# A change to a kernel

A Trainium2 kernel in Tile. Each change is traced through the code before it is run; then its result is given, and at the end why.

## The inputs

From the reference program:

~~~python
D_MODEL = 1024
BATCH = 1
SEQ = 256
DEPTH = 2
HEAD_DIM = 64
ROPE_DIM = HEAD_DIM // 4
ROPE_THETA = 500000.0
NORM_EPS = 1e-6
Q_BLOCK = 128
SCALE = HEAD_DIM ** -0.5
NEG = -1e30
FORCE = 1e9
NSA_HEADS = 5
CMP_BLOCK = 32
CMP_STRIDE = 16
CMP_HIDDEN = 128
SLC_BLOCK = 64
SLC_TOPN = 16
WIN = 512
DSA_HEADS = 5
IDX_HEADS = 8
IDX_DIM = 32
IDX_ROPE_DIM = IDX_DIM // 4
DSA_TOPK_MAX = 256
DIL_PAIRS = ((128, 1), (512, 4), (2048, 16))
DIL_HEADS_PER_GROUP = 2
DIL_HEADS = len(DIL_PAIRS) * DIL_HEADS_PER_GROUP
DIL_KEYS = DIL_PAIRS[0][0] // DIL_PAIRS[0][1] + 1
D_MIX = (NSA_HEADS + DSA_HEADS + DIL_HEADS) * HEAD_DIM
D_FF = 2816
CONV_WIDTH = 3
IN_SPLITS = (
    NSA_HEADS * HEAD_DIM,
    HEAD_DIM, HEAD_DIM,
    HEAD_DIM, HEAD_DIM,
    HEAD_DIM, HEAD_DIM,
    3 * NSA_HEADS,
    DSA_HEADS * HEAD_DIM, HEAD_DIM, HEAD_DIM,
    IDX_HEADS * IDX_DIM, IDX_DIM, IDX_HEADS,
    DIL_HEADS * HEAD_DIM, DIL_HEADS * HEAD_DIM, DIL_HEADS * HEAD_DIM,
)
def setup_inputs(seed: int = 0) -> dict:
    key = jax.random.key(seed)
    ks = jax.random.split(key, 13)
    nrm = lambda k, shape, scale: jax.random.normal(k, shape, jnp.float32) * scale
    return {
        'x': nrm(ks[0], (BATCH, SEQ, D_MODEL), 1.0),
        'norm1_g': 1.0 + nrm(ks[1], (DEPTH, D_MODEL), 0.01),
        'w_in': nrm(ks[2], (DEPTH, D_MODEL, D_IN), D_MODEL ** -0.5),
        'cmp_pos': nrm(ks[3], (DEPTH, 2, CMP_BLOCK, HEAD_DIM), 0.02),
        'cmp_w1': nrm(ks[4], (DEPTH, 2, CMP_BLOCK * HEAD_DIM, CMP_HIDDEN), (CMP_BLOCK * HEAD_DIM) ** -0.5),
        'cmp_w2': nrm(ks[5], (DEPTH, 2, CMP_HIDDEN, HEAD_DIM), CMP_HIDDEN ** -0.5),
        'w_out': nrm(ks[6], (DEPTH, D_MIX, D_MODEL), D_MIX ** -0.5),
        'norm2_g': 1.0 + nrm(ks[7], (DEPTH, D_MODEL), 0.01),
        'w_up': nrm(ks[8], (DEPTH, D_MODEL, 2 * D_FF), D_MODEL ** -0.5),
        'conv_w': nrm(ks[9], (DEPTH, CONV_WIDTH, D_FF), CONV_WIDTH ** -0.5),
        'conv_b': nrm(ks[10], (DEPTH, D_FF), 0.01),
        'w_down': nrm(ks[11], (DEPTH, D_FF, D_MODEL), D_FF ** -0.5),
        'final_g': 1.0 + nrm(ks[12], (D_MODEL,), 0.01),
    }
def setup_inputs(seed=0):
    import zlib
    import numpy as np
    out = dict(_drawn_inputs(seed))
    spreads = {}
    factors = {'norm1_g': 2.968, 'cmp_pos': 7.3, 'norm2_g': 3.979, 'conv_b': 5.569, 'final_g': 5.769}
    for name, (base, spread) in spreads.items():
        noise = np.random.default_rng([zlib.crc32(name.encode()), seed]).standard_normal(out[name].shape)
        drawn = base * np.exp(spread * noise) if base else spread * noise
        out[name] = __import__('jax').numpy.asarray(drawn.astype(out[name].dtype))
    for name, factor in factors.items():
        out[name] = (out[name] * factor).astype(out[name].dtype)
    return out
~~~

## The kernel

This version passes the check below. Parts that the changes do not touch are left out, as marked.

~~~python
import math
from contextlib import ExitStack, nullcontext
from functools import partial
from itertools import chain, zip_longest
import numpy as np
import concourse.bass as bass
import concourse.tile as tile
from concourse import mybir
from concourse._compat import with_exitstack
F32 = mybir.dt.float32
FR = mybir.dt.float32r
BF = mybir.dt.bfloat16
AF = mybir.ActivationFunctionType
OP = mybir.AluOpType
AX = mybir.AxisListType
L = 256
D = 1024
DEPTH = 2
DFF = 2816
NEG = -1e30
GONE = -3e38
LAG = 3
AHEAD = 5
NST, NHL = 5, 8
EPS = 1e-6
C_TAB, C_CB, C_M01, C_BLK, C_SEL, C_CAUS = 0, 96, 128, 160, 168, 184
CONSTS_W = C_CAUS + 128
B_CAUS, B_DIL = 0, 256
P_N2, P_CB, P_POS, P_CW = 0, 16, 60, 124
PARAMS_W = P_CW + 132
PIECES = ((0, 384), (384, 336), (1103, 360), (719, 384), (1463, 384), (1847, 384), (2231, 384))
W_IN = {c: sum(n for _, n in PIECES[:j]) for j, (c, n) in enumerate(PIECES)}
GROUPS = ((0, 1), (2, 3), (4,), (5, 6), (7,))
CONSTB_W = B_DIL + 6 * 128
def shape_constants():
    def rope(rot):
        inv = 1.0 / (500000.0 ** (np.arange(0, rot, 2, dtype=np.float32) / np.float32(rot)))
        ang = np.arange(L, dtype=np.float32)[:, None] * inv[None, :].astype(np.float32)
        c, s = np.cos(ang).astype(np.float32), np.sin(ang).astype(np.float32)
        return np.concatenate([c, c], 1), np.concatenate([s, -s], 1)
    ch, sh = rope(16)
    ci, si = rope(8)
    tab = np.concatenate([ch, sh, ci, si], 1).reshape(2, 128, 48).transpose(1, 0, 2)
    f = np.zeros((128, CONSTS_W), np.float32)
    f[:, C_SEL:C_SEL + 16] = (np.arange(128)[:, None] % 32) == np.arange(16)[None, :]
    f[:, C_TAB:C_TAB + 96] = tab.reshape(128, 96)
    t = np.arange(L).reshape(2, 128).T
    n = np.arange(16)
    ok = (16 * n[None, None, :] + 31 <= t[:, :, None]) & (n < 15)[None, None, :]
    f[:, C_CB:C_CB + 32] = np.where(ok, 0.0, -NEG).reshape(128, 32)
    f[:, C_M01:C_M01 + 32] = ok.reshape(128, 32)
    f[:80, C_BLK:C_BLK + 5] = (np.arange(80)[:, None] // 16) == np.arange(5)[None, :]
    d = np.arange(128)[:, None] - np.arange(128)[None, :]
    f[:, C_CAUS:C_CAUS + 128] = np.where(d >= 0, 0.0, NEG)
    b = np.zeros((128, CONSTB_W), np.float32)
    b[:, B_CAUS + 128:B_CAUS + 256] = np.where(d >= 0, 0.0, -NEG)
    for g, r in enumerate((1, 4, 16)):
        off = (d % r == 0) & (d + 128 <= 128 * r)
        diag = (d % r == 0) & (d >= 0)
        b[:, B_DIL + g * 256:B_DIL + g * 256 + 128] = np.where(off, 0.0, -NEG)
        b[:, B_DIL + g * 256 + 128:B_DIL + g * 256 + 256] = np.where(diag, 0.0, -NEG)
    import ml_dtypes
    return np.eye(128, dtype=np.float32), f, b.astype(ml_dtypes.bfloat16)
@with_exitstack
def trunk(ctx, tc, x, w_in, cmp_w1, cmp_w2, w_out, w_up, w_down, final_g, gains, params, eye, consts_f, consts_b, out):
    nc = tc.nc
    V, S, G, PE = nc.vector, nc.scalar, nc.gpsimd, nc.tensor
    keep = ctx.enter_context(tc.tile_pool(name="keep", bufs=1))
    wst = ctx.enter_context(tc.tile_pool(name="wst", bufs=1))
    act = ctx.enter_context(tc.tile_pool(name="act", bufs=1))
    def banks(es, *layout):
        pools = {r: es.enter_context(tc.tile_pool(name="ps_" + r, bufs=n, space=bass.MemoryType.PSUM,
                                                  reuse_waits="tile")) for r, n in layout}
        return lambda r: pools[r].tile([128, 512], F32, name="b" + r, tag=r)
    turn = [0]
    def evac(o, i):
        turn[0] += 1
        if turn[0] % 2:
            S.copy(o, i)
        else:
            V.tensor_copy(o, i)
    xr = keep.tile([128, 2, D], F32, name="xr")
    ident = keep.tile([128, 128], F32, name="ident")
    cola = keep.tile([128, 16], F32, name="cola")
    nc.sync.dma_start(xr[:, 0, 0:512], x[0, 0:128, 0:512])
    nc.scalar.dma_start(xr[:, 1, 0:512], x[0, 128:256, 0:512])
    nc.sync.dma_start(ident, eye)
    nc.scalar.dma_start(cola, gains)
    zero = keep.tile([128, 256], BF, name="zero")
    V.memset(zero, 0.0)
    warm = keep.tile([128, 2], F32, name="warm")
    V.memset(warm, 0.0)
    S.activation(warm, warm, AF.Exp)
    cf = keep.tile([128, CONSTS_W], F32, name="cf")
    cb = keep.tile([128, CONSTB_W], BF, name="cb")
    tab = cf[:, C_TAB:C_TAB + 96].rearrange("p (t c) -> p t c", t=2)
    cbias = cf[:, C_CB:C_CB + 32].rearrange("p (t n) -> p t n", t=2)
    cm01 = cf[:, C_M01:C_M01 + 32].rearrange("p (t n) -> p t n", t=2)
# ... lines 99 to 103 left out
    neghalf = keep.tile([128, 2], F32, name="neghalf")
    V.memset(neghalf, -0.5)
    cols = keep.tile([128, PARAMS_W], F32, name="cols")
# ... lines 107 to 109 left out
    def after(ins):
        return tc.issue_after(ins) if ins else nullcontext()
    def weight(src, a, n, then=None, behind=(None, None)):
        st = wst.tile([128, 1024], F32, name="st", tag="st", bufs=NST)
        hl = wst.tile([128, 2048], FR, name="hl", tag="hl", bufs=NHL)
# ... lines 115 to 124 left out
    def piece(w, o, p, n):
        return w[o:o + p * n].rearrange("(p n) -> p n", n=n)
    def w_in_chunk(i, c0, n, then=(None,) * 4, behind=(None, None)):
        w = piece(w_in[i], W_IN[c0] * D, 4 * 128, 2 * n)
        return [weight(w[h * 128:(h + 1) * 128], 2, n, then[h], behind) for h in range(4)]
    def rms(ss, name):
        ms = keep.tile([128, 2], F32, name=name + "m", tag="ms", bufs=2)
        r = keep.tile([128, 2], F32, name=name, tag="rstd", bufs=2)
        G.tensor_add(ms, ss[:, :, 0], ss[:, :, 1])
        G.tensor_scalar(ms, ms, 1.0 / D, EPS, op0=OP.mult, op1=OP.add)
        G.tensor_tensor(r, ms, neghalf, op=OP.pow)
        return r
    def sumsq(ss, t, n):
        junk = keep.tile([128, 512], BF, name="junk", tag="junk", bufs=1)
        return S.activation(junk, xr[:, t, n * 512:(n + 1) * 512], AF.Square, accum_out=ss[:, t, n:n + 1])
    def new_ssq():
        return keep.tile([128, 2, 2], F32, name="ssq", tag="ssq", bufs=2)
# ... lines 142 to 154 left out
    def act_half():
        z = act.tile([128, 4, 2, L], FR, name="ahl", tag="ahl", bufs=3)
        return z[:, :, 0, :], z[:, :, 1, :], z
    def act_pair():
        return tuple(zip(act_half(), act_half()))
    def mm3(b, ahi, alo, whi, wlo, first, last):
        PE.matmul(b, ahi, whi, start=first, stop=False)
        PE.matmul(b, ahi, wlo, start=False, stop=False)
        return PE.matmul(b, alo, whi, start=False, stop=last)
    for i in range(DEPTH):
        with ExitStack() as es:
# ... lines 166 to 169 left out
            pj = es.enter_context(tc.tile_pool(name="pj", bufs=1, reuse_waits="tile"))
            tmp = es.enter_context(tc.tile_pool(name="tmp", bufs=2, reuse_waits="tile"))
            w2 = pj.tile([128, 2, 64], F32, name="w2")
            first, squares = None, [None, None]
            if i == 0:
                def idle(n):
                    b = bank("d")
                    for j in range(n):
                        PE.matmul(b[:, :256], zero[:, 0:128], zero, start=j == 0, stop=j == n - 1)
                idle(16)
                def other_half():
                    for t in range(2):
                        nc.sync.dma_start(xr[:, t, 512:D], x[0, t * 128:(t + 1) * 128, 512:D])
# ... lines 183 to 190 left out
            rs8, rs16, rsh = (pj.tile([128, 2], F32, name=f"rs{j}") for j in range(3))
            def second_half(behind):
                with after(behind):
                    for k0 in (4, 6):
                        last = transposed(bank, xr, gain1[0], hhi, hlo, k0, 2, role="so"[k0 // 2 - 2])
                for t in range(2):
                    with after(last[0].ins):
                        squares[0] = sumsq(ssq, t, 0).ins
                    junk = pj.tile([128, 512], BF, name="junkv", tag="selb")
                    xs = xr[:, t, 512:D]
                    with after(last[1].ins):
                        squares[1] = V.scalar_tensor_tensor(junk, xs, 1.0, xs, op0=OP.mult, op1=OP.mult,
                                                            accum_out=ssq[:, t, 1:2]).ins
            def scales():
                nonlocal rstd
                rstd = rms(ssq, "rstd")
                for r, f in ((rs8, -0.125), (rs16, 0.0625), (rsh, 0.5)):
                    last = G.tensor_scalar(r, rstd, f, None, op0=OP.mult)
                with after(last.ins):
                    if i == 0:
                        nc.gpsimd.dma_start(cols, params)
                    nc.gpsimd.dma_start(w2, cmp_w2[i].rearrange("h (c d) -> h c d", c=2))
                    if i == 0:
                        nc.gpsimd.dma_start(cb, consts_b)
            def project(c0, n, done, wh=None, behind=(None, None), role="d"):
                wh = wh or w_in_chunk(i, c0, n, behind=behind)
                bs = [bank(role), bank(role)]
                for half in range(4):
                    for t in range(2):
                        for k in range(2):
                            kk = half * 2 + k
                            q = slice(t * 128, (t + 1) * 128)
                            newest[0] = mm3(bs[t][:, :n], hhi[kk // 4][:, kk % 4, q], hlo[kk // 4][:, kk % 4, q],
                                wh[half][0][:, k, :], wh[half][1][:, k, :], kk == 0, kk == 7)
                        yield
                for t in range(2):
                    f = done(t, bs[t])
                    if f:
                        later.append([LAG + t, f])
                yield
            dense, later, newest = [], [], [None]
            def fill(n=1000):
                while n and (dense or later):
                    n -= 1
                    for e in later:
                        e[0] -= 1
                    while later and later[0][0] <= 0:
                        later.pop(0)[1]()
                    while dense:
                        try:
                            next(dense[0])
                            break
                        except StopIteration:
                            dense.pop(0)
            def a_put(o, b, r, t):
                S.activation(o, b, AF.Copy, scale=r[:, t:t + 1])
            def v_put(o, b, r, t):
                V.tensor_scalar(o, b, r[:, t:t + 1], None, op0=OP.mult)
            def rope(src, dst, hw, t, e=None, twice=False):
# ... lines 250 to 256 left out
                p = tmp.tile(n, F32, name="rp", tag="rp")
                q = tmp.tile(n, F32, name="rq", tag="rq")
# ... lines 259 to 267 left out
            def heads(ap, nh, d=64):
                return ap.rearrange("p (h d) -> p h d", h=nh, d=d)
            def turned(ins):
                b = bank("t")
                for j, src in enumerate(ins):
                    PE.transpose(b[:, j * 128:(j + 1) * 128], src, ident)
                return heads(b, 4, 128)[:, :len(ins), :]
            def scores(groups, qk):
                bs = [bank("s") for _ in groups]
                for j in range(max(map(len, groups))):
                    for b, segs in zip(bs, groups):
                        for t, h, o, nk in segs[j:j + 1]:
                            qa, ka = qk(t, h, nk)
                            PE.matmul(b[:, o:o + nk], qa, ka, start=True, stop=True)
                return bs
            def softmax_group(b, P, segs, mask, nm, den, col):
                for t, h, o, nk in segs:
                    c = slice(col(t, h), col(t, h) + 1)
                    V.tensor_tensor_reduce(P[:, o:o + nk], b[:, o:o + nk], mask(t, h), 1.0, 3e38, op0=OP.add,
                                           op1=OP.min, accum_out=nm[:, c])
                    S.activation(P[:, o:o + nk], P[:, o:o + nk], AF.Exp, bias=nm[:, c], scale=-1.0,
                                 accum_out=den[:, c])
            def split(o, src):
                S.copy(o[0], src)
                V.tensor_sub(o[1], src, o[0].bitcast(F32))
            def turn_P(P, n, tag="T"):
                b = bank("t")
                for j in range(n):
                    PE.transpose(b[:, j * 128:(j + 1) * 128], P[:, j * 128:(j + 1) * 128], ident)
                T = tmp.tile([128, 4, 128], F32, name="T", tag=tag, bufs={"T": 4, "P": 5}[tag])
                evac(T[:, :n, :], heads(b, 4, 128)[:, :n, :])
                return T
            def in_a_row(todo):
                last = None
                for product in chain(*zip_longest(*todo)):
                    if product:
                        with after(last):
                            last = product().ins
            def values_t(parts, acc):
                todo = [[], []]
                for segs, T in parts:
                    for t, hs, o, nb in runs_of(segs):
                        for j in range(nb):
                            todo[hs[0] % 2].append((t, hs, T[:, o // 128 + j:o // 128 + nb * len(hs):nb, :], j, nb))
                def product(t, hs, mv, j, nb):
                    c, p = hs[0] // 2, 64 - 64 * (hs[0] % 2)
                    return PE.matmul(acc[c // 2][p:p + 64, c % 2:c % 2 + len(hs), t, :], vv[:, 2, j, :], mv,
                                     start=t == 1 and j == 0, stop=t == 0)
                for z in todo:
                    z.sort(key=lambda r: len(r[1]) < 2)
                in_a_row([[partial(product, *r) for r in z] for z in todo[::-1]])
            G5 = [[(1, 0, 0, 256), (1, 2, 256, 256)], [(1, 1, 0, 256), (1, 3, 256, 256)],
                  [(1, 4, 0, 256), (0, 0, 256, 128), (0, 2, 384, 128)],
                  [(0, 1, 0, 128), (0, 3, 128, 128), (0, 4, 256, 128)]]
            def slot(t, h):
                return (h // 2, h % 2) if h < 4 or t else (2, 1)
            def pairs(src, t):
                o = 256 if t else 192
                return [src[:, 0:128], src[:, 128:256], src[:, o:o + 128]]
            def runs_of(segs):
                r = []
                for t, h, o, nk in segs:
                    if r and r[-1][0] == t and r[-1][1][0] // 4 == h // 4:
                        r[-1][1].append(h)
                    else:
                        r.append((t, [h], o, nk // 128))
                return r
            m0 = act_half()[:2]
            vv = pj.tile([128, 3, 2, 64], F32, name="vv")
            PI = pj.tile([128, 2, 360], F32, name="PI")
            def put_i(t, b):
                a_put(PI[:, t, 64:352], b[:, 64:352], rstd, t)
                a_put(vv[:, 2, t, :], b[:, 0:64], rstd, t)
                v_put(PI[:, t, 352:360], b[:, 352:360], rs16, t)
                rope(heads(PI[:, t, 64:352], 9, 32), heads(PI[:, t, 64:352], 9, 32), 4, t)
            ik = pj.tile([128, L], FR, name="ik")
            selb = pj.tile([128, 2, 256], BF, name="selb", tag="selb")
            def indexer_keys():
                kd = tmp.tile([128, 2, 4, 32], F32, name="kd", tag="Q", bufs=3)
                S.copy(kd, PI[:, :, None, 320:352].to_broadcast([128, 2, 4, 32]))
                b = bank("t")
                for t in range(2):
                    PE.transpose(b[:, t * 128:(t + 1) * 128], kd[:, t].rearrange("p a d -> p (a d)"), ident)
                S.copy(ik, b[:, :256])
                for p in (32, 96):
                    V.tensor_sub(ik[p:p + 32, :], b[p:p + 32, :256], ik[p:p + 32, :].bitcast(F32))
                yield
            def indexer(t):
                nk = 128 * (t + 1)
                per = 512 // nk
                acc = pj.tile([128, nk], F32, name=f"acc{t}")
                if t:
                    G.memset(acc[:, :128], 0.0)
                G.tensor_copy(acc[:, nk - 128:], causf)
                for g in range(2):
                    qd = tmp.tile([128, 4, 4, 32], F32, name="qd", tag="Q", bufs=3)
                    q4 = heads(PI[:, t, 64 + 128 * g:192 + 128 * g], 4, 32)
                    S.copy(qd, q4[:, :, None, :].to_broadcast([128, 4, 4, 32]))
                    b = bank("t")
                    for j in range(4):
                        PE.transpose(b[:, j * 128:(j + 1) * 128], qd[:, j].rearrange("p a d -> p (a d)"), ident)
                    iq = tmp.tile([128, 512], FR, name="iq", tag="iq", bufs=1)
                    S.copy(iq, b)
                    V.tensor_sub(iq[64:128, :], b[64:128, :], iq[64:128, :].bitcast(F32))
                    for h0 in range(0, 4, per):
                        b = bank("s")
                        for j in range(per):
                            PE.matmul(b[:, j * nk:(j + 1) * nk], iq[:, (h0 + j) * 128:(h0 + j + 1) * 128], ik[:, :nk],
                                      start=True, stop=True)
                        r = tmp.tile([128, 512], F32, name="rel", tag="Q", bufs=3)
                        S.activation(r, b, AF.Relu)
                        for j in range(per):
                            h = 352 + 4 * g + h0 + j
                            V.scalar_tensor_tensor(acc, r[:, j * nk:(j + 1) * nk], PI[:, t, h:h + 1], acc,
                                                   op0=OP.mult, op1=OP.add)
                        yield
                for k in range(8):
                    m8 = tmp.tile([128, 8], F32, name="m8", tag="m8")
                    V.max(m8, acc)
                    V.match_replace(acc, m8, acc, GONE)
                    if k % 2:
                        yield
                V.tensor_scalar(selb[:, t, :nk], acc, GONE, -NEG, op0=OP.not_equal, op1=OP.mult)
                V.tensor_tensor(selb[:, t, nk - 128:nk], selb[:, t, nk - 128:nk], causw[:, 128:256], op=OP.max)
            qbT = pj.tile([128, 2, 4, 128], F32, name="qbT")
            kbT = qbT[:, :, 3, :]
            def put_b(t, b):
                PB = tmp.tile([128, 448], F32, name="PB", tag="PX")
                a_put(PB[:, 0:320], b[:, 0:320], rs8, t)
                v_put(heads(PB[:, 320:448], 2), b[:, None, 320:384].to_broadcast([128, 2, 64]), rstd, t)
                rope(heads(PB, 7), heads(PB, 7), 8, t)
                return lambda: evac(qbT[:, t], turned(pairs(PB, t) + [PB[:, 320:448]]))
            PA = pj.tile([128, 2, 512], F32, name="PA", tag="PA")
            qcT = pj.tile([128, 2, 3, 128], F32, name="qcT", tag="qcT")
            qrT = pj.tile([128, 2, 5, 128], FR, name="qrT", tag="qrT")
            def put_a0(t, b):
                QR = tmp.tile([128, 5, 2, 64], F32, name="QR", tag="PX")
                a_put(QR, heads(b[:, 0:320], 5)[:, :, None, :].to_broadcast([128, 5, 2, 64]), rs8, t)
                v_put(PA[:, t, 0:320], b[:, 0:320], rs8, t)
                v_put(PA[:, t, 320:512].rearrange("p (a d) -> p a d", d=64)[:, 0:3:2, :],
                      b[:, None, 320:384].to_broadcast([128, 2, 64]), rstd, t)
                rope(QR[:, :, 0], QR, 8, t, V, twice=True)
                def rest():
                    evac(qcT[:, t], turned(pairs(PA[:, t], t)))
                    for h, n in ((0, 3), (3, 2)):
                        b = turned([QR[:, h + j].rearrange("p a d -> p (a d)") for j in range(n)])
                        d = qrT[:, t, h:h + n, :]
                        S.copy(d, b)
                        V.tensor_sub(d[64:128], b[64:128], d[64:128].bitcast(F32))
                return rest
            PV = pj.tile([128, 2, 256], F32, name="PV")
            ksw = pj.tile([128, 2, 2, 2, 128], FR, name="ksw")
            gate = pj.tile([128, 2, 15], F32, name="gate")
            u2 = [pj.tile([128, 128], F32, name=f"u2{c}") for c in range(2)]
            def put_a1(t, b):
                v_put(PA[:, t, 384:448], b[:, 0:64], rstd, t)
                ab = b[:, 64:320].rearrange("p (a c d) -> p a c d", a=2, c=2)
                pv = PV[:, t].rearrange("p (a c d) -> p a c d", a=2, c=2)
                a_put(pv, ab[:, :, 0:1, :].to_broadcast([128, 2, 2, 64]), rstd, t)
                rope(pv, pv, 8, t, V)
                a_put(vv[:, 0:2, t, :], ab[:, :, 1, :], rstd, t)
                S.activation(gate[:, t], b[:, 320:335], AF.Tanh, scale=rsh[:, t:t + 1])
                def rest():
                    b = turned([PA[:, t, 320:448], PA[:, t, 384:512], PV[:, t, 0:128], PV[:, t, 128:256]])
                    for c in range(2):
                        for p in range(2):
                            q = slice(64 * p, 64 * p + 64)
                            V.tensor_copy(u2[c][q, t * 64:(t + 1) * 64], b[q, (c + p) % 2, p::2])
                    split([ksw[:, z, :, t, :] for z in range(2)], b[:, 2:4, :])
                return rest
            qT = pj.tile([128, 2, 3, 128], F32, name="qdT")
            kT = pj.tile([128, 3, 2, 128], F32, name="kdT")
            vd = pj.tile([128, 2, 384], F32, name="vd")
            def put_qk(r, dst):
                def put(t, b):
                    P_ = tmp.tile([128, 384], F32, name="PC", tag="PX")
                    a_put(P_, b[:, :384], r(), t)
                    rope(heads(P_, 6), heads(P_, 6), 8, t)
                    return lambda: evac(dst(t), turned([P_[:, a * 128:(a + 1) * 128] for a in range(3)]))
                return put
            dense += [project(0, 384, put_a0, first), project(384, 336, put_a1, behind=squares, role="s"),
                      project(1103, 360, put_i),
                      project(719, 384, put_b),
                      project(1463, 384, put_qk(lambda: rs8, lambda t: qT[:, t])),
                      project(1847, 384, put_qk(lambda: rstd, lambda t: kT[:, :, t, :])),
                      project(2231, 384, lambda t, b: a_put(vd[:, t, :], b[:, :384], rstd, t))]
            if i == 0:
                fill(1)
                second_half(newest[0].ins)
                scales()
                fill(17 + AHEAD)
            else:
                scales()
                fill(18 + AHEAD)
            V.tensor_scalar(gate, gate, 0.5, 0.5, op0=OP.mult, op1=OP.add)
            gt = gate.rearrange("p t (h c) -> p t h c", c=3)
            oa = []
            def accumulator():
                return [bank("o").rearrange("p (c t q) -> p c t q", c=2, t=2) for _ in range(2)]
            def compressed():
                raw2 = []
                for c in range(2):
                    r = pj.tile([128, 17, 16], F32, name=f"raw{c}", tag=f"raw{c}")
                    G.memset(r[:, 0:16, 15], 0.0)
                    G.memset(r[:, 16], 0.0)
                    V.tensor_tensor(r[:, 0:16, 0:15],
                                    bass.AP(tensor=u2[c].tensor, offset=u2[c].offset,
                                            ap=[u2[c].ap[0], [1, 16], [8, 15]]),
                                    colp[:, i, c, :, None].to_broadcast([128, 16, 15]), op=OP.add)
                    raw2.append(r.rearrange("p j n -> p (j n)"))
                hs_ = []
                for c in range(2):
                    w1 = wst.tile([128, 16, 128], F32, name="w1", tag="hl", bufs=NHL)
                    nc.sync.dma_start(w1.rearrange("p j h -> p (j h)"), cmp_w1[i, c])
                    hb = bank("o")
                    for j in range(16):
                        PE.matmul(hb[32 * (j % 4):32 * (j % 4) + 32, 0:128], raw2[c][:, 16 * j:16 * j + 32], w1[:, j],
                                  start=j < 4, stop=j > 11)
                    yield
                    o = tmp.tile([128, 128], F32, name="hsum", tag="hsum")
                    V.tensor_copy(o, hb[:, 0:128])
                    hs_.append(o)
                hb = bank("o")
                for c in range(2):
                    PE.matmul(hb[:, c * 16:(c + 1) * 16], hs_[c], sel, start=True, stop=True)
                yield
                hx = pj.tile([128, 32], F32, name="hx")
                V.tensor_copy(hx, hb[:, :32])
                h3 = pj.tile([128, 32], F32, name="h3")
                V.tensor_mul(h3, hx, hx)
                V.tensor_scalar(h3, h3, 0.044715, 1.0, op0=OP.mult, op1=OP.add)
                V.tensor_mul(h3, h3, hx)
                S.activation(h3, h3, AF.Tanh, scale=math.sqrt(2.0 / math.pi))
                V.tensor_scalar(hx, hx, 0.5, None, op0=OP.mult)
                hid = pj.tile([128, 2, 16], F32, name="hid")
                V.scalar_tensor_tensor(hid.rearrange("p c n -> p (c n)"), h3, 1.0, hx, op0=OP.add, op1=OP.mult)
                vb = bank("o")
                w2k = pj.tile([128, 2, 64], F32, name="w2k")
                G.tensor_copy(w2k, w2[:, 0, None, :].to_broadcast([128, 2, 64]))
                PE.matmul(vb[:, 0:16], w2k.rearrange("p a d -> p (a d)"), hid[:, 0, :], start=True, stop=True)
                hr = pj.tile([128, 5, 16], F32, name="hr")
                V.tensor_copy(hr, hid[:, 1, None, :].to_broadcast([128, 5, 16]))
                PE.matmul(vb[:80, 64:128], hr.rearrange("p h n -> p (h n)"), w2[:, 1, :], start=True, stop=True)
                kbd = pj.tile([128, 2, 16], F32, name="kbd")
                V.memset(kbd, 0.0)
                V.tensor_copy(kbd[0:64, 0, :], vb[0:64, 0:16])
                V.tensor_copy(kbd[64:128, 1, :], vb[64:128, 0:16])
                vbd = pj.tile([80, 5, 64], F32, name="vbd")
                V.tensor_tensor(vbd, vb[:80, None, 64:128].to_broadcast([80, 5, 64]),
                                blk[:, :, None].to_broadcast([80, 5, 64]), op=OP.mult)
                yield
                sb = bank("s")
                for t in range(2):
                    for h2 in range(3):
                        o = t * 80 + h2 * 32
                        k2 = kbd.rearrange("p a n -> p (a n)") if h2 < 2 else kbd[:, slot(t, 4)[1], :]
                        PE.matmul(sb[:, o:o + k2.shape[1]], qcT[:, t, h2, :], k2, start=True, stop=True)
                sc = pj.tile([128, 2, 5, 16], F32, name="sc")
                V.tensor_tensor(sc, sb[:, :160].rearrange("p (t h n) -> p t h n", t=2, h=5),
                                cbias[:, :, None, :].to_broadcast([128, 2, 5, 16]), op=OP.add)
                cm = pj.tile([128, 2, 5], F32, name="cm")
                V.tensor_reduce(cm, sc, axis=AX.X, op=OP.min)
                V.tensor_tensor(sc, sc, cm[:, :, :, None].to_broadcast([128, 2, 5, 16]), op=OP.subtract)
                S.activation(sc, sc, AF.Exp, scale=-1.0)
                V.tensor_tensor(sc, sc, cm01[:, :, None, :].to_broadcast([128, 2, 5, 16]), op=OP.mult)
                cden = pj.tile([128, 2, 5], F32, name="cden")
                V.tensor_reduce(cden, sc, axis=AX.X, op=OP.add)
                V.tensor_scalar(cden, cden, 1e-30, None, op0=OP.max)
                cfac = pj.tile([128, 2, 5], F32, name="cfac")
                V.reciprocal(cfac, cden)
                V.tensor_mul(cfac, cfac, gt[:, :, :, 0])
                V.tensor_tensor(sc, sc, cfac[:, :, :, None].to_broadcast([128, 2, 5, 16]), op=OP.mult)
                yield
                pcT = pj.tile([80, 2, 128], F32, name="pcT")
                b = bank("t")
                for t in range(2):
                    PE.transpose(b[:80, t * 128:(t + 1) * 128], sc[:, t].rearrange("p h n -> p (h n)"), ident)
                evac(pcT, b[:80, :256].rearrange("p (t c) -> p t c", t=2))
                oa.append(accumulator())
                for c in range(3):
                    w = vbd.rearrange("p h d -> p (h d)")[:, c * 128:min(c * 128 + 128, 320)]
                    PE.matmul(oa[0][c // 2][:w.shape[1], c % 2].rearrange("p t c -> p (t c)"), w,
                              pcT.rearrange("p t c -> p (t c)"), start=c != 1, stop=False)
                yield
            def caus_bias(t, h):
                return causw[:, 0 if t else 128:256]
            def indexed(acc):
                nm = pj.tile([128, 12], F32, name="nm")
                den, rec = (pj.tile([128, 4, 3], F32, name=z) for z in ("den", "rec"))
                def qk(t, h, nk):
                    j, p = slot(t, h)
                    return qbT[64 * p:64 * p + 64, t, j, :], kbT[64 * p:64 * p + 64, :nk // 128, :]
                def part(ps):
                    values_t([(segs, turn_P(P, sum(z[3] for z in segs) // 128)) for segs, P in ps], acc)
                ready = []
                for g, segs in enumerate(G5):
                    at = {s[:2]: g * 3 + j for j, s in enumerate(segs)}
                    if g % 2 == 0:
                        bs = scores(G5[g:g + 2], qk)
                    P = tmp.tile([128, 512], F32, name="P", tag="P", bufs=5)
                    softmax_group(bs[g % 2], P, segs, lambda t, h: selb[:, t, :128 * (t + 1)], nm,
                                  den.rearrange("p g j -> p (g j)"), lambda t, h: at[t, h])
                    n = len(segs)
                    V.reciprocal(rec[:, g, :n], den[:, g, :n])
                    for j, (t, h, o, nk) in enumerate(segs):
                        V.tensor_scalar(P[:, o:o + nk], P[:, o:o + nk], rec[:, g, j:j + 1], None, op0=OP.mult)
                    yield
                    ready.append((segs, P))
                    if g == 2:
                        part(ready[:2])
                        yield
                part(ready[2:])
                yield
            def both():
                nm, den, rec = (pj.tile([128, 8, 4], F32, name=z) for z in ("nms", "dens", "recs"))
                GN = [[(1, 0)], [(1, 1)], [(1, 2)], [(1, 3)], [(1, 4)], [(0, 4)], [(0, 0), (0, 1)], [(0, 2), (0, 3)]]
                ready = []
                def values():
                    todo = [[], []]
                    Ts = [(segs, turn_P(P, 2 * sum(t + 1 for t, _ in segs))) for segs, P in ready]
                    ready.clear()
                    yield
                    for segs, T in Ts[::-1]:
                        for x, (t, h) in enumerate(segs):
                            for j in range(2 * t + 2):
                                todo[h % 2].append((t, h, j, T[:, 2 * x + j, :]))
                    def product(t, h, j, mv):
                        return PE.matmul(oa[0][h // 4][64 * (h % 2):64 * (h % 2) + 64, h // 2 % 2, t, :],
                                         vv[:, j // (t + 1), j % (t + 1), :], mv, start=False,
                                         stop=(t, h, j) in ((0, 0, 1), (0, 1, 1), (1, 4, 3)))
                    in_a_row([[partial(product, *r) for r in z] for z in todo[::-1]])
                    yield
                for g, segs in enumerate(GN):
                    b = bank("s")
                    P = tmp.tile([128, 512], F32, name="P", tag="P", bufs=5)
                    for x, (t, h) in enumerate(segs):
                        for z in range(2):
                            if t:
                                o, k = b, ksw[:, z].rearrange("p a t c -> p (a t c)")
                            else:
                                o, k = heads(b[:, x * 256:x * 256 + 256], 2, 128), ksw[:, z, :, 0, :]
                            PE.matmul(o, qrT[:, t, h, :], k, start=z == 0, stop=z == 1)
                    n = 0
                    for x, (t, h) in enumerate(segs):
                        for a in range(2):
                            nk = 128 * (t + 1)
                            o = slice(x * 256 + a * nk, x * 256 + (a + 1) * nk)
                            V.tensor_tensor_reduce(P[:, o], b[:, o], caus_bias(t, h), 1.0, 3e38, op0=OP.add,
                                                   op1=OP.min, accum_out=nm[:, g, n:n + 1])
                            S.activation(P[:, o], P[:, o], AF.Exp, bias=nm[:, g, n:n + 1], scale=-1.0,
                                         accum_out=den[:, g, n:n + 1])
                            n += 1
                    V.reciprocal(rec[:, g, :n], den[:, g, :n])
                    t, h = segs[0]
                    V.tensor_mul(rec[:, g, :n].rearrange("p (h c) -> p h c", c=2),
                                 rec[:, g, :n].rearrange("p (h c) -> p h c", c=2), gt[:, t, h:h + n // 2, 1:3])
                    for k in range(n):
                        o = slice(k * 128 * (t + 1), (k + 1) * 128 * (t + 1))
                        V.tensor_scalar(P[:, o], P[:, o], rec[:, g, k:k + 1], None, op0=OP.mult)
                    ready.append((segs, P))
                    yield
                    if g % 4 == 3:
                        yield from values()
            xs_ = chain(compressed(), both())
            ys_ = chain(indexer_keys(), indexer(1), indexer(0))
            for n, _ in enumerate(xs_):
                fill(2)
                if n:
                    next(ys_, None)
            for _ in ys_:
                fill(1)
            split([z[:, 0:2, :] for z in m0], oa[0][0].rearrange("p c t q -> p c (t q)"))
            split([z[0:64, 2, :] for z in m0], oa[0][1][0:64, 0].rearrange("p t q -> p (t q)"))
            ob = accumulator()
            for _ in indexed(ob):
                fill(1)
            fill()
            m1 = act_half()[:2]
            ob = [o.rearrange("p c t q -> p c (t q)") for o in ob]
            split([z[64:128, 2:4, :] for z in m0], ob[0][64:128])
            split([z[0:64, 3, :] for z in m0], ob[0][0:64, 0])
            split([z[0:64, 0, :] for z in m1], ob[0][0:64, 1])
            split([z[64:128, 0, :] for z in m1], ob[1][64:128, 0])
            mhi, mlo = zip(m0, m1)
            ssq = new_ssq()
            def out_part(*groups):
                ks = sum(groups, ())
                for n in range(2):
                    bs = [bank("d"), bank("d")]
                    for g in groups:
                        wh, wl = weight(piece(w_out[i], (8 * n + g[0]) * 128 * 512, 128, len(g) * 512), len(g), 512)
                        for k in g:
                            for t in range(2):
                                q = slice(t * 128, (t + 1) * 128)
                                mm3(bs[t], mhi[k // 4][:, k % 4, q], mlo[k // 4][:, k % 4, q], wh[:, k - g[0]],
                                    wl[:, k - g[0]], k == ks[0], k == ks[-1])
                        yield
                    for t in range(2):
                        xs = xr[:, t, n * 512:(n + 1) * 512]
                        V.tensor_tensor(xs, bs[t], xs, op=OP.add)
                yield
            dense.append(out_part(*GROUPS[:3]))
            nm = pj.tile([128, 12], F32, name="nmd")
            den = pj.tile([128, 12], F32, name="dend")
            ob = accumulator()
            Pd = [pj.tile([128, 2, 384], F32, name=f"Pd{g}", tag=z) for g, z in enumerate(("PA", "qcT", "qrT"))]
            def qk(t, h, nk):
                p = 64 * (h % 2)
                return qT[p:p + 64, t, h // 2, :], kT[p:p + 64, h // 2, :nk // 128, :]
            def dil_bias(t, h):
                return dilw[h // 2][:, 0 if t else 128:256]
            for g in range(3):
                two = [[(0, h, 0, 128), (1, h, 128, 256)] for h in (2 * g, 2 * g + 1)]
                for p, (b, segs) in enumerate(zip(scores(two, qk), two)):
                    softmax_group(b, Pd[g][:, p], segs, dil_bias, nm, den, lambda t, h: t * 6 + h)
            nm4 = nm.rearrange("p (t g h) -> p t h g", t=2, g=3)
            mm_ = pj.tile([128, 2, 2], F32, name="mmd")
            V.tensor_reduce(mm_, nm4, axis=AX.X, op=OP.min)
            fac = pj.tile([128, 2, 3, 2], F32, name="facd")
            V.tensor_tensor(fac, mm_[:, :, None, :].to_broadcast([128, 2, 3, 2]),
                            nm.rearrange("p (t g h) -> p t g h", t=2, g=3), op=OP.subtract)
            S.activation(fac, fac, AF.Exp)
            zz = pj.tile([128, 2, 3, 2], F32, name="zz")
            V.tensor_mul(zz, fac, den.rearrange("p (t g h) -> p t g h", t=2, g=3))
            zs = pj.tile([128, 2, 2], F32, name="zs")
            V.tensor_reduce(zs, zz.rearrange("p t g h -> p t h g"), axis=AX.X, op=OP.add)
            V.reciprocal(zs, zs)
            V.tensor_tensor(fac, fac, zs[:, :, None, :].to_broadcast([128, 2, 3, 2]), op=OP.mult)
            fill(1)
            Ts = []
            for g in range(3):
                for p in range(2):
                    for t, z in ((0, slice(0, 128)), (1, slice(128, 384))):
                        x, r = Pd[g][:, p, z], fac[:, t, g, p:p + 1]
                        if t:
                            S.activation(x, x, AF.Copy, scale=r)
                        else:
                            V.tensor_scalar(x, x, r, None, op0=OP.mult)
                Ts.append([turn_P(Pd[g][:, p], 3, "TP"[(2 * g + p) // 4]) for p in range(2)])
            def product(g, p, j):
                h = 2 * g + p
                return PE.matmul(ob[g // 2][64 * p:64 * p + 64, g % 2, j:2, :], vd[:, j, h * 64:(h + 1) * 64],
                                 Ts[g][p][:, 2 * j:2 + j, :], start=j == 0, stop=j == 1)
            in_a_row([[partial(product, g, p, j) for g in (2, 1, 0) for j in range(2)] for p in (1, 0)])
# ... lines 712 to 718 left out
            def half2(n):
                for t in range(2):
                    sumsq(ssq, t, n)
                for k0 in (0, 2):
                    transposed(bank, xr, gain2[i], hhi, hlo, 4 * n + k0, 2)
# ... lines 724 to 727 left out
            R = keep.tile([128, 2, L], F32, name="R", tag="R", bufs=1)
# ... lines 729 to 734 left out
            R = R.rearrange("p a c -> p (a c)")
        with ExitStack() as es:
            order = ("n0", "n1", "u0", "u1") if i == 0 else ("n0", "u0", "n1", "u1")
            bank = banks(es, *((r, 2) for r in order))
            mp = es.enter_context(tc.tile_pool(name="mp", bufs=2, reuse_waits="tile"))
            dn = {}
            NF = DFF // 256
            hs = {}
            def up(f):
# ... lines 744 to 750 left out
                bs, sums = {}, [mp.tile([128, 2, L], F32, name=n, tag=n) for n in ("sa", "su")]
                for au, s, ks in order:
# ... lines 753 to 760 left out
                    if ks[-1] == 7:
                        cross = mp.tile([128, L], F32, name="cross", tag="cross", bufs=4)
                        S.copy(cross, o[:, L:])
                        V.tensor_tensor(sums[au][:, s], o[:, :L], cross, op=OP.add)
                        if s == 1 and au == 0:
                            a = mp.tile([128, 512], F32, name="a", tag="a")
                            V.tensor_mul(a, sums[0].rearrange("p s t -> p (s t)"), R)
                c = mp.tile([128, 512], F32, name="c", tag="c")
# ... lines 769 to 776 left out
                th = mp.tile([128, 512], F32, name="th", tag="th")
# ... lines 778 to 780 left out
                u = mp.tile([128, 2, L], F32, name="u", tag="u")
                h_hi = mp.tile([128, 2, L], FR, name="h_hi", tag="h_hi")
                h_lo = mp.tile([128, 2, L], FR, name="h_lo", tag="h_lo")
# ... lines 784 to 791 left out
            def down(fs, which, part=slice(0, 512), into=None):
                for n, t in which:
                    f1 = NF - 3 if i == DEPTH - 1 and (n, t) == (1, 1) and into is None else NF - 1
                    for f in fs:
                        h_hi, h_lo, wd = hs[f]
                        for s in range(2):
                            wh, wl = wd[s]
                            q, c = slice(t * 128, (t + 1) * 128), slice(n * 512 + part.start, n * 512 + part.stop)
                            mm3(dn[n, t] if into is None else into, h_hi[:, s, q], h_lo[:, s, q], wh[:, 0, c], wl[:, 0, c],
                                f == (0 if into is None else fs[0]) and s == 0, f == f1 and s == 1)
            def add(n, t, part=slice(0, 512), b=None):
                xs = xr[:, t, n * 512 + part.start:n * 512 + part.stop]
                V.tensor_tensor(xs, dn[n, t] if b is None else b, xs, op=OP.add)
                return xs
# ... lines 806 to 829 left out
            fg = wst.tile([128, D], F32, name="fg", tag="st", bufs=NST)
            nc.gpsimd.dma_start(fg, bass.AP(tensor=final_g.tensor, offset=final_g.offset, ap=[[0, 128], [1, D]]))
            add(1, 1)
            for t in range(2):
                m = [keep.tile([128, 1], F32, name=f"fin{j}{t}") for j in range(3)]
                sq = keep.tile([128, 3], F32, name=f"fins{t}")
                r = keep.tile([128, 1], F32, name=f"finr{t}")
                y = mp.tile([128, D], F32, name="y", tag="y", bufs=2)
                pieces = [(0, 0, 512), (1, 0, 512)] if t == 0 else [(0, 0, 512), (1, 0, 256), (1, 256, 512)]
                for j, (n, a, b) in enumerate(pieces):
# ... lines 840 to 844 left out
                    junk = keep.tile([128, 512], BF, name="junk", tag="junk", bufs=1)
# ... lines 846 to 877 left out
def kernel(**inputs):
# ... lines 879 to 885 left out
    for name, a in given:
        arrays[f"in_{name}_dram"] = a
        args.append(nc.dram_tensor(f"in_{name}_dram", a.shape, mybir.dt.from_np(a.dtype), kind="ExternalInput").ap())
    args.append(nc.dram_tensor("out_0_dram", (1, L, D), F32, kind="ExternalOutput").ap())
# ... lines 890 to 894 left out
~~~

## The check

Each version is built for the chip and then run in the instruction-level simulator with its race detector on. The run must end, and the outputs must be finite and agree with the reference within bounds. A version can fail by a data race, a semaphore race, a deadlock, NaN or inf, wrong values, a read of memory that it has not written, or a refusal by the build. The simulator fills memory that was never written with NaN and refuses most reads of bytes that still belong to an earlier tile. Tile gives a tile its slot at its first write; tiles of one tag take their slots in the order in which the code first writes them, while other ready work may be reordered; a deadlock over slots is found when the kernel is built.

## Change 1, to the kernel above

~~~diff
--- before.py
+++ after.py
@@ -20,7 +20,7 @@
 NEG = -1e30
 GONE = -3e38
 LAG = 3
-AHEAD = 5
+AHEAD = 4
 NST, NHL = 5, 8
 EPS = 1e-6
 C_TAB, C_CB, C_M01, C_BLK, C_SEL, C_CAUS = 0, 96, 128, 160, 168, 184
@@ -345,13 +345,13 @@
             def indexer_keys():
                 kd = tmp.tile([128, 2, 4, 32], F32, name="kd", tag="Q", bufs=3)
                 S.copy(kd, PI[:, :, None, 320:352].to_broadcast([128, 2, 4, 32]))
+                yield
                 b = bank("t")
                 for t in range(2):
                     PE.transpose(b[:, t * 128:(t + 1) * 128], kd[:, t].rearrange("p a d -> p (a d)"), ident)
                 S.copy(ik, b[:, :256])
                 for p in (32, 96):
                     V.tensor_sub(ik[p:p + 32, :], b[p:p + 32, :256], ik[p:p + 32, :].bitcast(F32))
-                yield
             def indexer(t):
                 nk = 128 * (t + 1)
                 per = 512 // nk
@@ -475,6 +475,7 @@
                                             ap=[u2[c].ap[0], [1, 16], [8, 15]]),
                                     colp[:, i, c, :, None].to_broadcast([128, 16, 15]), op=OP.add)
                     raw2.append(r.rearrange("p j n -> p (j n)"))
+                yield
                 hs_ = []
                 for c in range(2):
                     w1 = wst.tile([128, 16, 128], F32, name="w1", tag="hl", bufs=NHL)
@@ -632,7 +633,7 @@
             ys_ = chain(indexer_keys(), indexer(1), indexer(0))
             for n, _ in enumerate(xs_):
                 fill(2)
-                if n:
+                if n > 1:
                     next(ys_, None)
             for _ in ys_:
                 fill(1)
~~~

### Trace

1. Hunks in diff order.
- `AHEAD` 5 to 4: the first fill becomes `fill(21)` after `fill(1)` for i=0, and `fill(22)` for i=1.
- `indexer_keys`: the yield moves to just after `S.copy(kd, PI[...320:352])`. The "t" bank, `ik` and the first segment of `indexer(1)` now share one `next`.
- `compressed`: a new yield after `raw2`, so the `w1` tiles (tag "hl") and `hb` come one `fill(2)` later.
- `if n > 1`: `ys_` starts at n=2.

2. Counting fill trips. Each `project` yields 8 times in the matmul loops, then calls `done`, then yields a ninth time. On StopIteration the same trip pops it and starts the next one. Project p therefore owns trips 9p+1 to 9p+9, and `done` is traced in trip 9p+9: put_a0 at 9, put_a1 at 18, put_i at 27, put_b at 36. The i=0 path gives 1+17+AHEAD, the same total as 18+AHEAD. That total was 23 and is now 22.

3. The deferred `rest` of put_a1. Trip 18 appends `[3, f]` for t=0 and `[4, f]` for t=1, after that trip's decrement. Each trip runs `e[0] -= 1` before `later.pop(0)[1]()`. Counts for t=0: 2 at trip 19, 1 at 20, 0 at 21, traced. For t=1: 3, 2, 1, then 0 at trip 22, traced.

4. Does `compressed` read `u2` before t=1 fills it? Its first segment reads `ap=[.., [1, 16], [8, 15]]`, with maximum column 15+8·14=127, so it covers `t * 64:(t + 1) * 64` for both t. `enumerate(xs_)` runs that segment after trip 22, and `V.tensor_copy(u2[c][q, t * 64:(t + 1) * 64], ...)` for t=1 is traced in trip 22. The margin is zero trips, but the write comes first. `ksw` is written in the same `rest`. `gate` is written at trip 18, before `V.tensor_scalar(gate, ...)`. `qcT` and `qrT` are done by trip 13.

5. When is `PI` first read outside `put_i`? Passing version: 23, n=0 gives 25, n=1 gives 27, then `next(ys_)` runs after put_i in trip 27. New version: 22, n=0 gives 24, n=1 gives 26 (no `ys_`), n=2 gives 28, then `S.copy(kd, PI...)`. put_i at trip 27 wrote `PI[:, t, 64:360]` and applied rope for both t, and it returns no deferred function. The read is ordered after the write.

6. Tag "Q" (bufs=3) across the moved yield. `kd` is written at n=2. Between n=2 and n=3 come one `compressed` segment and `fill(2)` (trips 29 and 30, matmuls of project 3), and neither allocates "Q". At n=3 the transposes read `kd`, then `qd` and `rel` take the other two slots. The next "Q" tile reuses the slot of `kd`, whose readers are already traced. No tile waits on a later-traced reader.

7. Bank "t" in `indexer_keys` is taken and fully read (`S.copy(ik, ...)`, two `V.tensor_sub`) inside one segment, before the indexer's `bank("t")`. `ik` is written before `ik[:, :nk]` is read. After StopIteration of `indexer_keys`, `chain` moves into `indexer(1)` within the same call, so no step is lost. The S and V reads of one bank are serialized by Tile, and the instructions themselves are unchanged.

8. Can tag "hl" (8 slots) deadlock? `weight` is partly left out; the printed lines give one `hl` tile per call, four per project. Project 2 allocates four at trip 19. Passing order: w1 c=0 after trip 23, c=1 after 25, project 3 at 28. New order: raw segment after 22, w1 c=0 after 24, c=1 after 26, project 3 at 28. The allocation sequence is identical: P2×4, w1, w1, P3×4. A w1 reuses a slot of project 1, whose matmuls end by trip 17. P3's last two tiles reuse P2's first two, which are read by trip 22. Every release is traced before its reuse.

9. Banks "o" and "s". `hb` and `vb` come only from `compressed` until `accumulator()`, so their order is unchanged; `hb` c=0 is copied out in the next segment, before a third "o" tile. Every "s" bank in `compressed`, `both` and `indexer` is read within its own segment. Project 1 holds its two "s" banks until trip 18, before any of these. The pool sizes are left out.

10. The tail. `xs_` gains one yield and `ys_` starts one n later; `for _ in ys_: fill(1)` drains the rest, so `selb` is complete before `indexed`. `qbT` is written at trips 39 and 40. `xs_` has 8+8+4=20 yields, reaching trip 62, which is past that. `qT`, `kT` and `vd` are complete by the final `fill()`. Tag "PX" (2 slots) is used only by fill-driven code, whose relative order is unchanged. `Tanh` and `Exp` compute the same values in any order.

11. No fault is found; the change only moves the trace order. The riskiest access is the `u2` read after `fill(… + AHEAD)`, closed by `later.pop(0)[1]()` running the t=1 `rest` in trip 22 exactly. The next riskiest is the `PI` read, closed by `if n > 1` (trip 28 against 27). This version is expected to pass.

Verdict before the run: it passes the check (chance of passing: 90 in 100).

### Result

The version passed the check.

## Why change 1 passed

A near version read memory that it had not written, or went out of bounds:

~~~text
RuntimeError: Attempt to read data for sbuf tensor PI_175 (id: 32) accessed memory that's uninitialized
~~~

From that version to this one:

~~~diff
--- before.py
+++ after.py
@@ -21,5 +21,5 @@
 GONE = -3e38
 LAG = 3
-AHEAD = 5
+AHEAD = 4
 NST, NHL = 5, 8
 EPS = 1e-6
@@ -353,5 +353,4 @@
                 for p in (32, 96):
                     V.tensor_sub(ik[p:p + 32, :], b[p:p + 32, :256], ik[p:p + 32, :].bitcast(F32))
-                yield
             def indexer(t):
                 nk = 128 * (t + 1)
@@ -477,4 +476,5 @@
                                     colp[:, i, c, :, None].to_broadcast([128, 16, 15]), op=OP.add)
                     raw2.append(r.rearrange("p j n -> p (j n)"))
+                yield
                 hs_ = []
                 for c in range(2):
@@ -632,7 +632,8 @@
             xs_ = chain(compressed(), both())
             ys_ = chain(indexer_keys(), indexer(1), indexer(0))
-            for _ in xs_:
+            for n, _ in enumerate(xs_):
                 fill(2)
-                next(ys_, None)
+                if n > 1:
+                    next(ys_, None)
             for _ in ys_:
                 fill(1)
~~~

The weak place is `S.copy(kd, PI[:, :, None, 320:352]...)`, the first read of `PI` outside `put_i`. The rule comes from the code and the message: the generators fix the trace order, and a read traced before any write meets unwritten bytes.

Each `project` takes nine `fill` trips, so `put_i` of the third project writes `PI` in trip 27.

- **This version:** with `AHEAD = 4` the opening fills total 22 trips. `fill(2)` reaches 24, 26 and 28 at n = 0, 1, 2, and `if n > 1` holds `next(ys_, None)` until trip 28, after the write.
- **Near version:** it had 23 trips and no guard, so `indexer_keys` began after trip 25, two trips before `put_i`. That fits the uninitialized `PI_175`. The message names no instruction, but the `kd` copy is the only read of `PI` in the code that this version traces before trip 27.
- **Original kernel:** the same copy was protected by `if n:`, since 23+2+2 = 27.
- **`AHEAD = 4` with `if n:` (not run):** the read would come after trip 26, too early.

The lower `AHEAD` also leaves `u2` no spare trip. The t=1 `rest` of `put_a1` is queued at trip 18 with count 4 and traced in trip 22, just before `compressed` reads it. No run on a chip is shown.

The trace in hindsight. The forecast was right. Step 5 decided it (read after trip 28, write in trip 27), together with step 4 for `u2` at trip 22.

Step 10 is false in "8+8+4=20 yields, reaching trip 62". `compressed` has 7 yields, so `xs_` has 7+8+4 = 19 and reaches trip 22+38 = 60. That is still past the `qbT` writes at trips 39 and 40.

Step 8 rested on the left-out body of `weight` and on an assumed slot rotation, and step 9 on left-out pool sizes. The build and the simulator pass settle both: no slot deadlock occurred.

To carry over. When a change alters a head-start count or the guard that starts one of several interleaved generators, count the driver's trips up to each consumer's first read and compare with the trip that traces the producer's write, including deferred callbacks.
